# A change to a kernel

A Trainium2 kernel in raw Bass. Each change is traced through the code before it is run; then its result is given, and at the end why.

## The inputs

From the reference program:

~~~python
D_MODEL = 1024
BATCH = 1
SEQ = 256
DEPTH = 2
GRID_W = 64
CTX_LEN = 256
D_FF = ((8 * D_MODEL // 3 + 255) // 256) * 256
HALF_STEP = 0.5
N_MOD = 9
RMS_EPS = 1e-6
NEG_INF = -1e30
CONV_CH = D_MODEL // 4
CONV_K = 3
POOL_CH = D_MODEL // 4
POOL_WINDOWS = (2, 4, 8, 16)
POOL_GROUP = POOL_CH // 4
NA_HEAD_DIM = 64
NA_CH = D_MODEL // 2
NA_HEADS = NA_CH // NA_HEAD_DIM
NA_KH_MAX = 8
NA_KW = 16
NA_QC = 16
NA_KB = NA_QC + NA_KW - 1
D_MIX = CONV_CH + POOL_CH + NA_CH
OFF_B = CONV_CH
OFF_C = 2 * CONV_CH
OFF_P = 3 * CONV_CH
OFF_Q = 3 * CONV_CH + POOL_CH
OFF_K = OFF_Q + NA_CH
OFF_V = OFF_K + NA_CH
D_IN = OFF_V + NA_CH
HEAD_DIM = 64
SWA_Q_HEADS = 8
SWA_KV_HEADS = 2
SWA_WINDOW = 128
SB_HEADS = 8
SB_Q_BLOCK = 128
MOBA_HEADS = 8
MOBA_BLOCK = 256
MOBA_TOPK = 3
MOBA_Q_CHUNK = 16
BRANCH_WIDTH = 512
N_BRANCHES = 3
D_FF_2 = 2816
CONV_WIDTH = 3
ROPE_THETA = 10000.0
D_IN_2 = sum(IN_SIZES)
_drawn_inputs = setup_inputs
def setup_inputs(seed=0):
    out = dict(first_inputs(seed))
    for name, value in second_inputs(seed + 1).items():
        if name != "x":
            out[name + "_2"] = value
    return out
def setup_inputs(seed=0):
    import zlib
    import numpy as np
    out = dict(_drawn_inputs(seed))
    spreads = {}
    factors = {'b_mod': 2.696,
     'norm_g': 3.592,
     'rpb': 8.0,
     'norm_mix_2': 3.762,
     'sinks_2': 7.261,
     'norm_ffn_2': 2.798,
     'conv_b_2': 5.707,
     'norm_final_2': 2.822}
    for name, (base, spread) in spreads.items():
        noise = np.random.default_rng([zlib.crc32(name.encode()), seed]).standard_normal(out[name].shape)
        drawn = base * np.exp(spread * noise) if base else spread * noise
        out[name] = __import__('jax').numpy.asarray(drawn.astype(out[name].dtype))
    for name, factor in factors.items():
        out[name] = (out[name] * factor).astype(out[name].dtype)
    return out
~~~

## The kernel

This version passes the check below. Parts that the changes do not touch are left out, as marked.

~~~python
import concourse.bass as bass
from concourse import mybir
from contextlib import ExitStack
import numpy as np
F32 = mybir.dt.float32
F32R = mybir.dt.float32r
ALU = mybir.AluOpType
ACT = mybir.ActivationFunctionType
AX = mybir.AxisListType
P = 128
D = 1024
KD = D // P
S = 256
DEPTH = 2
DFF = 2816
FT = DFF // P
# ... lines 17 to 22 left out
N_QKV = 30
N_GATE = 24
# ... lines 25 to 38 left out
def constant_table():
    parts = {}
    row = np.arange(P)
    parts["ident"] = np.eye(P)
# ... lines 43 to 69 left out
    at, cols = 0, {}
    for name, a in parts.items():
        cols[name] = (at, at + a.shape[1])
        at += a.shape[1]
    return np.concatenate([a.astype(np.float32) for a in parts.values()], 1), cols
CONSTS, CONST_COLS = constant_table()
FIRST_COLS = CONST_COLS["ident"][1]
class Phase:
    def __init__(self, kind, n, k, width, source, start, **more):
        self.kind, self.n, self.k, self.width, self.source, self.start = kind, n, k, width, source, start
        self.more = more
        self.quads = more.get("quads") is not None
        self.lead = more.get("quads") or 0
        self.stride = 4
def build_program(nc, x, c, ctx, c_ctx, w_mod, b_mod, norm_g, ffn_w_in, ffn_w_out, w_in, conv_w, pool_w,
                  pool_scale, rpb, w_out, final_g, norm_mix_2, w_in_2, b_gate_2, sinks_2, w_branch_2,
                  w_out_2, norm_ffn_2, w_up_2, conv_w_2, conv_b_2, w_down_2, norm_final_2, consts, out):
    K = 1024
    base = 17 * K
    region = {}
    at = base
    for name, size in (("x", 16 * K), ("h", 32 * K), ("g", 40 * K), ("raw", 16 * K), ("hi", 16 * K), ("lo", 16 * K),
                       ("mod", 16 * K), ("bias", 12 * K), ("vt", 9 * K + 256), ("scr", 16 * K)):
        region[name] = at
        at += size
    top = [at]
# ... lines 96 to 101 left out
    X = fixed("X", [P, KD, 512], F32, region["x"])
# ... lines 103 to 106 left out
    U = fixed("U", [P, N_IN, 512], F32, region["g"])
# ... lines 108 to 114 left out
    bias_t = fixed("bias_t", [P, 8, 6, 64], F32, region["bias"])
# ... lines 116 to 119 left out
    piece_home = [region["g"] + 24 * K, region["g"] + 32 * K, region["vt"], region["mod"] + 8 * K, region["scr"], region["bias"]]
# ... lines 121 to 131 left out
    spread_copy = fixed("spread_copy", [P, S], F32, region["bias"] + 10 * K)
# ... lines 133 to 141 left out
    probs = fixed("probs", [P, 2, 2, 512], F32, region["scr"])
    probs_t = fixed("probs_t", [P, 2, 2, 512], F32, region["scr"] + 8 * K)
# ... lines 144 to 151 left out
    k_swap = fixed("k_swap", [P, S], F32, region["bias"] + 8 * K)
    rope_t = fixed("rope_t", [P, 2, S], F32, region["bias"] + 9 * K)
# ... lines 154 to 161 left out
    neg_max = small("neg_max", [P, 16])
# ... lines 163 to 206 left out
        a, b = CONST_COLS[name]
        return const[:, a:b]
    ident, rot, tri = table("ident"), table("rot"), table("tri")
    psum = nc.alloc_psum_tensor("psum", [P, 8, 512], F32)
    bank = [psum[:, b, :] for b in range(8)]
    STAT = bank[4]
# ... lines 213 to 218 stand in the diff
    s_ident = sem("s_ident")
    s_tables = sem("s_tables")
    s_rows_first = sem("s_rows_first")
    s_rows = sem("s_rows")
    s_rows_late = sem("s_rows_late")
    s_tok = [sem(f"s_tok{tb}") for tb in range(4)]
# ... lines 225 to 276 left out
    mix_pe = sem("mix_pe")
# ... lines 278 to 284 left out
    max_done = sem("max_done")
    sink_neg = sem("sink_neg")
    sink_ready = sem("sink_ready")
    exp_done = sem("exp_done")
# ... lines 289 to 291 left out
    pt_copy = sem("pt_copy")
    pv_done = sem("pv_done")
# ... lines 294 to 303 left out
    mix_pool = sem("mix_pool")
# ... lines 305 to 325 left out
    def gemm(kind, n, k, width, source, **more):
# ... lines 327 to 336 left out
        ph.two = width == S and (kind == "glu" or kind == "residual" and more.get("moving") == "g" and not more["stats"])
        ph.p0, ph.c0 = parts[0], copies[0]
# ... lines 339 to 342 left out
        before = [p for what, p in plan if what == "gemm"][-1:]
# ... lines 344 to 351 left out
        if plan and plan[-1][0] == "norm" and plan[-1][1].get("halves"):
            ph.more["halved"] = nm = plan[-1][1]
            nm["next"] = ph
        moving = more.get("moving", "h")
# ... lines 356 to 373 left out
    def norm(kind, **more):
# ... lines 375 to 377 left out
        halves = more.get("halves", False)
# ... lines 379 to 423 left out
    def ffn(width, w1, w2, seg, stats, conv_layer=None, quads_at={}, then_read={}):
        for third, tiles in enumerate(THIRDS):
            gemm("glu" if conv_layer is None else "conv_glu", 2 * tiles, KD, width,
                 pair_source(w1, third), pair=True, layer=conv_layer, third=third, quads=quads_at.get(("glu", third)))
            for read in then_read.get(third, ()):
                plan.append(("mod_read", read))
            gemm("residual", KD, tiles, width, plain_source(w2, 0, third * 8, tiles), seg=seg,
                 stats=stats and third == 2, moving="g", norm_next=n_norm[0], hidden_end=hidden[0],
                 quads=quads_at.get(("residual", third)))
# ... lines 433 to 479 left out
        ffn(S, w_up_2[layer], w_down_2[layer], None, True, conv_layer=layer)
# ... lines 481 to 483 left out
    counts = dict(job=0, masked=0, swa=0, inv=0, pv=0, out=0, vt=0, misc=0, sb=0, rope=0, bias=0)
    all_jobs = []
    def value_step(j, region):
        counts["pv"] += 1
        j["pv"], j["region"], j["out_free"] = counts["pv"], region, counts["out"]
# ... lines 489 to 491 left out
    def new_job(what, pair, qt, layer):
# ... lines 493 to 498 left out
        return dict(n=n, what=what, pair=pair, qt=qt, layer=layer, c0=4 * (n % 4), masked=counts["masked"],
                    swa=counts["swa"], inv=counts["inv"], first=False)
    def add_job(at, j, start, weights, turn, values):
        at(start, "scores", j)
        at(start + weights, "weights", j)
        at(start + turn, "turn", j)
        at(start + values, "values", j)
        if j["what"] != "near" or j["qt"] == 1:
            at(start + values, "out", j)
    IN_TICK = ("values", "sb_values", "weights", "turn", "scores", "sb_scores", "sb_log", "sb_remain", "out", "sb_out",
               "rope_add", "swap", "rope", "turn_v", "bias", "conv_in", "conv_out", "sigmoid", "unit")
    def ordered(ticks):
        return [item for tick in sorted(ticks) for item in sorted(ticks[tick], key=lambda item: IN_TICK.index(item[0]))]
    def block1_items(at_):
        two, layer = at_["streams"] == 2, at_["layer"]
        ticks = {}
        def at(tick, what, arg):
# ... lines 516 to 518 left out
        for q in range(at_["fill"].n):
            parts = at_["fill"].more["widths"][q] // S
            for part in range(parts):
                at(tick, "unit", (q, part, parts))
# ... lines 523 to 525 left out
        for j in range(6):
            at(j // 3, "bias", j)
        for j in range(4):
            at(3 + 2 * j, "turn_v", j)
        jobs = []
        for pair in range(4):
            if two:
                jobs.append(new_job("ctx", pair, 0, layer))
# ... lines 534 to 540 stand in the diff
        items = ordered(ticks)
        last_turn = max(i for i, item in enumerate(items) if item[0] == "turn")
        last_value = max(i for i, item in enumerate(items) if item[0] == "values")
        tail = items[last_turn + 1:last_value]
        steps = [("mix_step", k) for k in Y_ORDER]
        items = items[:last_turn] + [("conv_in", None), ("conv_out", None)] + steps[0:1] + [items[last_turn]] + steps[1:2] + \
            [("pooled", None)] + tail + items[last_value:] + steps[2:]
        at_["jobs"] = jobs
        return items
    def block2_items(at_):
        layer = at_["layer"]
        ticks = {}
        def at(tick, what, arg):
            ticks.setdefault(tick, []).append((what, arg))
        for q in range(at_["fill"].n):
            at(q, "unit", (q, 0, 1))
        for tick, tiles in ((0, (4,)), (1, (0, 1)), (2, (2, 3)), (17, (18, 19)), (20, (22, 23)), (24, (20, 21)), (26, (24, 25))):
            r = dict(tiles=tiles, r=counts["rope"])
            counts["rope"] += 1
            at(tick, "rope", r)
            at(tick + 1, "rope_add", r)
        at(1, "swap", None)
        for tick, j in ((4, 0), (12, 1), (14, 2), (25, 3), (28, 4)):
            at(tick, "turn_v", j)
        jobs = [new_job("swa", pair, 0, layer) for pair in range(4)]
        for m, j in enumerate(jobs):
            add_job(at, j, SWA_FIRST + 2 * m, 1, 3, 4)
        sb = []
        for pair in range(4):
# ... lines 570 to 572 left out
            at(12 + pair, "sb_scores", z)
            at(16 + pair // 2, "sb_log", z)
            at(19 + pair, "sb_remain", z)
            at(21 + pair, "sb_values", z)
            at(21 + pair, "sb_out", z)
        moba = [new_job("moba", pair, 0, layer) for pair in range(4)]
        for m, j in enumerate(moba):
            j["first"] = m == 0
            add_job(at, j, 25 + 4 * m, 2, 3, 4)
        for i, tick in enumerate((42, 44, 48)):
            at(tick, "sigmoid", i)
        at_["jobs"], at_["sb"] = jobs + moba, sb
# ... lines 585 to 587 left out
    for kind, ph in plan:
        if kind != "attend":
            continue
        ph["bias0"] = counts["bias"]
        if ph["block"] == 1:
            counts["bias"] += 6
# ... lines 594 to 598 left out
        ph["pv0"] = counts["pv"]
# ... lines 600 to 618 left out
            elif what == "rope":
                ph["misc_at"]["r", arg["r"]] = counts["misc"]
                for tile in arg["tiles"]:
                    ph["rope_at"][tile] = arg["r"] + 1
                counts["misc"] += 1
        assert done == sorted(done) and seen == sorted(seen)
# ... lines 625 to 630 stand in the diff
                z["log0"] = 3 * ph["sb"][0]["n"]
                z["turned"] = ph["jobs"][2 if z["first"] else 3]["n"] + 1
                z["free_z"] = ph["jobs"][3 if z["pair"] == 3 else 2]["pv"]
                z["free_scores"] = ph["jobs"][3]["n"] + 1
            ph["jobs"][4]["free_z"] = ph["sb"][3]["pv"]
        if ph["block"] == 1:
            ph["pair_out"] = {j["pair"]: j["out"] for j in ph["jobs"] if j["what"] == "near" and j["qt"] == 1}
            for j in ph["jobs"]:
                j["pair_scores"] = 1 + max(i["n"] for i in ph["jobs"] if i["pair"] == j["pair"])
# ... lines 640 to 694 left out
    def stat_width(nm):
        return 512 if nm["kind"] == "double" else nm.get("width", S)
    def moving_wait(ph, k):
        m = ph.more.get("moving", "h")
# ... lines 699 to 712 left out
    def at_least(eng, semaphore, value):
        if isinstance(value, int) and value <= 0:
            return
        eng.wait_ge(semaphore, value)
    def phase_steps(ph):
        return ph.n // ph.stride, ph.n % ph.stride
    def moving_of(ph):
        m = ph.more.get("moving", "h")
        if ph.kind in ("glu",) or (m == "h" and ph.more.get("dst") == "U"):
# ... lines 722 to 732 left out
    def _(sp):
# ... lines 734 to 737 left out
        def sp_tokens():
# ... lines 739 to 742 left out
            for j in range(START_QUADS):
                for p in (2 * j, 2 * j + 1):
                    at_least(sp, quad_pe, p - 5)
# ... lines 746 to 750 left out
        def load(ph, i, u):
# ... lines 752 to 754 left out
            kk, cc = weights.shape[1], weights.shape[2]
            at_least(sp, lo_done, t - 3)
            sp.dma_start(raw[:, slot, 0:kk * cc].rearrange("p (k c) -> p k c", c=cc), weights).then_inc(raw_in[slot], 16)
# ... lines 758 to 793 left out
    def _(act):
        def split_ahead(ph, u, i):
# ... lines 796 to 800 left out
            at_least(act, acc_done, t - 3)
            act.activation(w_hi[:, slot, :], raw[:, slot, :], ACT.Copy).then_inc(hi_done, 1)
# ... lines 803 to 809 left out
        def act_tokens():
            act.activation(warm[:, 0:1], eps[:, 0:1], ACT.Sqrt)
            for tb in range(4):
                act.wait_ge(s_tok[tb], 16)
                at_least(act, tok_sq, tb)
                act.activation(sq[:, :, :].rearrange("p a t -> p (a t)"), tokens_in[:, tb, :], ACT.Square,
                               accum_out=row_sum[:, tb:tb + 1]).then_inc(stat_done if tb == 3 else tok_sq, 1)
        def first_split(t):
# ... lines 818 to 820 left out
            at_least(act, slot_free, t - 3)
            act.activation(w_hi[:, t % SLOTS, :], raw[:, t % SLOTS, :], ACT.Copy).then_inc(hi_done, 1)
# ... lines 823 to 833 left out
        def square_half(nm, s, k):
# ... lines 835 to 840 left out
            act.activation(sq[:, k % 2, s * S:s * S + S], X[:, k, s * S:s * S + S], ACT.Square).then_inc(sq_done, 1)
# ... lines 842 to 845 left out
        def high_half(nm, s, k):
            seg = nm["seg"]
            act.wait_ge(n_mul, nm["a0"] + KD * s + k + 1)
            act.activation(H_hi[:, k, s * S:s * S + S], nm["tile"][:, k, :], ACT.Identity,
                           bias=modv[:, seg, 0, k, s:s + 1]).then_inc(h_hi_done, 1)
# ... lines 851 to 874 left out
        def act_gemm(ph):
            k = ph.kind
            squares = k == "residual" and ph.more["stats"]
            def square_after(f):
# ... lines 879 to 881 left out
                if "ends" in ph.more:
                    square(ph.more["norm_next"], f, src)
                    act.activation(T2[:, f, :], src, ACT.Copy, scale=vec("norm_final", f)).then_inc(final_gain, 1)
                    return
                square(ph.more["norm_next"], f, src, vec("final_g", f) if nm and nm["kind"] == "double" else None)
                if nm:
                    if nm["kind"] == "double":
                        act.wait_ge(gain_done, 1)
                    act.activation(XG_hi[:, f, :], src, ACT.Copy, scale=gain_of(nm, f)).then_inc(xg_hi, 1)
# ... lines 891 to 893 left out
            def step(i, first, last, n_units=ph.stride):
                for u in range(n_units):
# ... lines 896 to 905 left out
                    if k == "glu" and ph.two:
# ... lines 907 to 912 left out
                        if u < 2:
                            at_least(act, acc_free, step_end - ph.stride - 2 + 2 * u)
                        else:
                            at_least(act, g_lo_done, ph.g0 + 2 * i + u - 3)
                        act.activation(dst, bank[b][:, S:2 * S], ACT.Copy).then_inc(part_copied, 1)
                        for e in ((0, 1) if u == 3 else ()):
                            act.wait_ge(acc_free, step_end + 2 * e - 2)
                            act.activation(G_hi[:, 2 * i + e, 0:S], g32[:, e, 0:S], ACT.Copy).then_inc(g_hi_done, 1)
                    elif k == "glu":
                        step_end = ph.start + ph.stride * (i + 1)
                        if v < 2:
                            act.wait_ge(acc_done, t + 1)
                            at_least(act, acc_free, step_end - ph.stride - 2 + 2 * v)
                            act.activation(sil[:, v, 0:width], bank[b][:, 0:width], ACT.Silu).then_inc(silu_done, 1)
                        else:
                            act.wait_ge(acc_free, step_end + 2 * (v - 3))
                            act.activation(G_hi[:, 2 * i + v - 2, 0:width], g32[:, v - 2, 0:width],
                                           ACT.Copy).then_inc(g_hi_done, 1)
                    elif k == "conv_glu":
# ... lines 932 to 944 left out
                        if u < 2:
                            at_least(act, g_mul_done, g - GLU_TILES - 1)
                            dst = sil
                        else:
                            at_least(act, g_lo_done, g - 1)
                            dst = g32
                        act.activation(dst[:, u % 2, 0:S], bank[b][:, 0:S], ACT.Identity,
                                       scale=vec("conv_w_2", (layer * 3 + 2) * 2 * FT + f),
                                       bias=vec("conv_b_2", layer * 2 * FT + f)).then_inc(conv0_done, 1)
                    elif k == "branch" and i == 2 and u > 0:
                        merged_hi(u - 1)
            def merged_hi(u):
                act.wait_ge(merge_step, ph.merge0 + 4 + u + 1)
                for e in range(2):
                    ins = act.activation(H2_hi[:, 2 * u + e, :], merged[:, 2 * u + e, :], ACT.Copy)
# ... lines 960 to 977 left out
        def hidden_hi(ph, i, e):
            act.wait_ge(g_mul_done, ph.gm0 + 2 * i + e + 1)
            act.activation(G2_hi[:, 2 * i + e, :], g32[:, e, 0:S], ACT.Copy).then_inc(g_hi_done, 1)
# ... lines 981 to 983 left out
        def act_norm_stats(nm):
            r, width = nm["r"], nm.get("width", S)
            if nm.get("halves"):
                root_half(nm, 1)
                return
            if nm["kind"] == "first":
                act.wait_ge(tok_sq, 3)
                act.wait_ge(stat_done, 1)
                act.activation(rstd_tok[:, 0:4], row_sum[:, 0:4], ACT.Sqrt, scale=1.0 / D, bias=eps[:, 0:1]).then_inc(rms_done, 1)
# ... lines 993 to 998 left out
            ins = act.activation(rstd_tok[:, 0:width // P], stat_of(nm)[:, 0:width // P], ACT.Sqrt, scale=1.0 / D, bias=eps[:, 0:1])
            if nm["kind"] == "double":
                ins = act.activation(rstd_tok[:, 2:4], rstd_tok[:, 2:4], ACT.Sqrt, scale=1.0 / D, bias=eps2[:, 0:1])
            ins.then_inc(rms_done, 1)
        def act_norm(nm):
            r, width = nm["r"], nm.get("width", S)
            if nm["kind"] == "final":
                act.wait_ge(rstd_done, nm["root0"] + 1)
                for fh in range(2):
                    act.wait_ge(final_t, 2)
                    act.activation(tokens_out[:, 1, fh * 512:fh * 512 + 512], bank[6 + fh][:, :], ACT.Copy,
                                   scale=rstd_tok[:, 1:2]).then_inc(final_copy_act, 1)
                return
            if nm.get("halves"):
# ... lines 1013 to 1017 left out
            if nm["kind"] == "first":
                for k in range(KD):
# ... lines 1020 to 1022 left out
                    act.activation(H_hi[:, k, :], T1[:, k, :], ACT.Copy).then_inc(h_hi_done, 1)
# ... lines 1024 to 1026 left out
            elif nm["kind"] == "mod":
                seg = nm["seg"]
                for k in range(KD):
                    act.wait_ge(n_mul, nm["a0"] + k + 1)
                    act.activation(H_hi[:, k, 0:S], T1[:, k, 0:S], ACT.Identity, bias=modv[:, seg, 0, k, 0:1]) \
                       .then_inc(h_hi_done, 1)
            elif nm["kind"] in ("plain", "double"):
                for k in range(KD):
                    act.wait_ge(n_mul, nm["a0"] + k + 1)
                    act.activation(H2_hi[:, k, :], T2[:, k, :], ACT.Copy).then_inc(h_hi_done, 1)
                    if k == 2 and nm["next"].kind == "store":
                        split_ahead(nm["next"], 1, 0)
        def act_conv(mx):
            layer, w = mx["layer"], mx["streams"] * S
            act.wait_ge(mix_dve, mx["dve0"] + 1)
            for j in range(2):
                act.activation(U[:, 4 + j, 0:w], U[:, j, 0:w], ACT.Copy,
                               scale=vec("conv_w", (layer * 3 + 1) * 2 + j)).then_inc(mix_act, 1)
        def act_pooled(mx):
            layer = mx["layer"]
            for s in range(mx["streams"]):
                act.wait_ge(mix_pe, mx["pe0"] + 2 * s + 2)
                for j in range(2):
                    act.activation(U[:, 6 + j, s * S:s * S + S], bank[4 + s][:, j * S:j * S + S], ACT.Copy,
                                   scale=vec("pool_scale", layer * 2 + j)).then_inc(mix_act, 1)
        def act_unit(at_, q, part, parts, split=True):
# ... lines 1053 to 1055 left out
            if part == parts - 1:
# ... lines 1057 to 1062 left out
                if at_["block"] == 1:
                    act.activation(U[:, f, 0:width], src, ACT.Copy).then_inc(acc_free, 1)
                elif f < N_QKV:
                    act.activation(U2[:, f, :], src, ACT.Copy).then_inc(acc_free, 1)
                else:
                    act.activation(gates[:, f - N_QKV, :], src, ACT.Identity,
                                   bias=vec("b_gate", at_["layer"] * N_GATE + f - N_QKV)).then_inc(acc_free, 1)
        def act_scores(j):
            n, c0, what = j["n"], j["c0"], j["what"]
            act.wait_ge(max_done, n + 1)
            at_least(act, pt_done, n - 1)
            if j["first"]:
                act.wait_ge(pv_done, j["free_z"])
            if what == "near":
                cols = [(0, 512, 0)]
            elif what == "ctx":
                cols = [(0, S, 0), (S, 512, 1)]
            else:
                cols = [(0, P, 0), (P, 384, 1)]
# ... lines 1082 to 1088 stand in the diff
                ins = act.activation(sink_e[:, c0:c0 + 4], sink_e[:, c0:c0 + 4], ACT.Exp)
            ins.then_inc(exp_done, 1)
        def act_turn(j):
            n = j["n"]
# ... lines 1093 to 1099 stand in the diff
            act.activation(sb_e[j][:, :, :], sb_z[:, j, :, :], ACT.Abs).then_inc(sb_log, 1)
            act.wait_ge(sb_log, z["log0"] + 2 * j + 1)
            act.activation(sb_e[j][:, :, :], sb_e[j][:, :, :], ACT.Exp, scale=-1.0).then_inc(sb_log, 1)
        def act_sb_log(z):
            j = z["pair"]
            act.wait_ge(sb_log, z["log0"] + 8 + j)
            act.activation(sb_e[j][:, :, :], sb_e[j][:, :, :], ACT.Ln, bias=ones[:, 0:1]).then_inc(sb_log, 1)
        def act_sb_remain(z):
            z_ = sb_z[:, z["pair"], :, :]
            act.wait_ge(sb_diff, z["n"] + 1)
            act.activation(z_, z_, ACT.Exp).then_inc(sb_weight, 1)
# ... lines 1111 to 1114 left out
        def act_attend(at_):
            split, turned = set(), set()
            for what, arg in at_["items"]:
                if what == "unit":
                    act_unit(at_, *arg, split=arg[0] not in split)
                elif what == "scores":
# ... lines 1121 to 1124 left out
                    if arg["what"] == "swa" and arg["pair"] > 0:
                        last = at_["jobs"][arg["pair"] - 1]
# ... lines 1127 to 1156 left out
    def _(dve):
# ... lines 1158 to 1169 left out
        def dve_tokens():
            for q in range(8):
                tb, h = q // 2, q % 2
                dve.wait_ge(init_t, q + 2)
                dve.tensor_copy(X[:, 4 * h:4 * h + 4, tb * P:tb * P + P], bank[q % 4].rearrange("p (f t) -> p f t", t=P)) \
# ... lines 1175 to 1183 left out
        def piece_rows(p):
            a = p % 2
            dve.wait_ge(quad_pe, p + 1)
            at_least(dve, quad_turned, p - 1)
            dve.tensor_copy(mod_rows[:, 2 * P * a:2 * P * a + 2 * P], bank[5 + a][:, 0:2 * P]).then_inc(quad_rows, 1)
        def piece_sums(p):
# ... lines 1190 to 1192 left out
            dve.tensor_reduce(modv[:, 0, 1 - a, 2 * j:2 * j + 2, :], src, AX.X, ALU.add).then_inc(quad_summed, 1)
        def quad_products(q, u):
            n = 16 * (q - START_QUADS)
            for k in (2 * u, 2 * u + 1):
                if k % 4 == 0:
                    dve.wait_ge(quad_in[k // 4], 16 * (q - START_QUADS + 1))
                if k == 0:
                    at_least(dve, quad_folded, 3 * (q - START_QUADS) - 2)
# ... lines 1201 to 1209 left out
        def quad_reduce(q):
            n = q - START_QUADS
            dve.wait_ge(quad_step, 16 * n + 16)
            dve.tensor_reduce(quad_cols[:, 0, :], quad_acc[:, :, :].rearrange("p s (b c) -> p (s b) c", c=32), AX.X, ALU.add,
# ... lines 1214 to 1252 left out
        def first_norm(nm):
            def spread_pair(j):
                for k in (2 * j, 2 * j + 1):
                    dve.tensor_tensor(T1[:, k, :], X[:, k, :], STAT[:, :], ALU.mult).then_inc(n_mul, 1)
# ... lines 1257 to 1386 left out
        def dve_gemm(ph):
# ... lines 1388 to 1397 left out
            def step(i, first, last, n_units=ph.stride):
# ... lines 1399 to 1401 left out
                for u in range(n_units):
# ... lines 1403 to 1414 left out
                    if k == "glu" and ph.two:
                        dst = (sil if v < 2 else g32)[:, v % 2, 0:S]
                        dve.wait_ge(part_copied, ph.c0 + 4 * i + v + 1)
# ... lines 1418 to 1450 left out
                    elif k == "residual":
# ... lines 1452 to 1456 left out
                        elif ph.two:
                            dve.scalar_tensor_tensor(X[:, f, 0:S], bank[b][:, S:2 * S], modv[:, ph.more["seg"], 2, f, 0:1],
                                                     X[:, f, 0:S], ALU.mult, ALU.add).then_inc(parts_added, 1)
# ... lines 1460 to 1462 left out
                        else:
                            for s in range(width // S):
                                cols = slice(s * S, s * S + S)
                                ins = dve.scalar_tensor_tensor(X[:, f, cols], bank[b][:, cols],
                                                               modv[:, ph.more["seg"], 2, f, s:s + 1], X[:, f, cols],
# ... lines 1468 to 1471 left out
                    elif k == "store" and first and ph.more.get("scale_first"):
# ... lines 1473 to 1512 left out
        def dve_norm_stats(nm):
            r, width = nm["r"], stat_width(nm)
            if nm.get("halves"):
# ... lines 1516 to 1530 left out
            for tb in range(width // P):
                ins = dve.tensor_scalar(rstd_diag[:, tb, :], ident, rstd_tok[:, tb:tb + 1], None, ALU.mult)
            ins.then_inc(diag_done, 1)
        def dve_norm(nm):
            width, kind = nm.get("width", S), nm["kind"]
            if nm.get("halves"):
# ... lines 1537 to 1557 left out
            if kind == "mod":
                dve.wait_ge(mod_ready, 2 * nm["seg"] + 1)
                seg = nm["seg"]
                for k in range(KD + 2):
                    if k < KD:
                        dve.scalar_tensor_tensor(T1[:, k, 0:S], X[:, k, 0:S], modv[:, seg, 1, k, 0:1], STAT[:, 0:S],
# ... lines 1564 to 1568 left out
            else:
                dve.tensor_copy(spread_copy[:, :], spread_of(nm)).then_inc(rs_copied, 1)
                for k in range(KD):
# ... lines 1572 to 1579 left out
                    src = X[:, k, 0:S] if kind == "double" else X2[:, k, :]
                    dve.scalar_tensor_tensor(T2[:, k, :], src, gain_of(nm, k), spread_of(nm), ALU.mult, ALU.mult).then_inc(n_mul, 1)
        def dve_renorm():
            for k in range(KD):
                dve.scalar_tensor_tensor(X2[:, k, :], X[:, k, 0:S], vec("final_g", k), STAT[:, 0:S],
# ... lines 1585 to 1629 left out
        def dve_rope(at_, r):
# ... lines 1631 to 1633 left out
            at_least(dve, rope_dve, r["r"])
# ... lines 1635 to 1647 left out
                dve.tensor_scalar(sink[:, :], sink[:, :], -1.0, None, ALU.mult).then_inc(sink_neg, 1)
                dve.wait_ge(sink_neg, 1)
        def dve_scores(at_, j):
            n, c0, what, pair = j["n"], j["c0"], j["what"], j["pair"]
            dve.wait_ge(sc_done, n + 1)
            if what == "near":
# ... lines 1654 to 1667 stand in the diff
                dve.scalar_tensor_tensor(score2[:, :, 0:384], score2[:, :, 0:384], SCALE, mask, ALU.mult, ALU.add) \
                   .then_inc(mask_done, 1)
                dve.wait_ge(mask_done, j["masked"])
                dve.tensor_reduce(neg_max[:, c0:c0 + 2], score2[:, :, 0:P], AX.X, ALU.max, negate=True)
                ins = dve.tensor_reduce(neg_max[:, c0 + 2:c0 + 4], score2[:, :, P:384], AX.X, ALU.max, negate=True)
                if what == "swa":
# ... lines 1674 to 1676 left out
                    m = neg_max[:, c0:c0 + 4].rearrange("p (s e) -> p s e", e=2)
                    sunk = sink[:, h:h + 2].unsqueeze(1).to_broadcast([P, 2, 2])
                    dve.tensor_tensor(m, m, sunk, ALU.min).then_inc(max_done, 1)
                    dve.wait_ge(max_done, n + 1)
                    dve.tensor_tensor(sink_e[:, c0:c0 + 4].rearrange("p (s e) -> p s e", e=2), m, sunk, ALU.subtract) \
                       .then_inc(sink_ready, 1)
                else:
                    ins.then_inc(max_done, 1)
        def dve_weights(j):
            n, c0, what = j["n"], j["c0"], j["what"]
            ns = 2 if what == "near" else 4
            dve.wait_ge(exp_done, n + 1)
            if what == "swa":
                dve.tensor_tensor(row_sum[:, c0:c0 + 4], row_sum[:, c0:c0 + 4], sink_e[:, c0:c0 + 4], ALU.add) \
                   .then_inc(inv_step, 1)
                dve.wait_ge(inv_step, j["inv"] - 1)
            dve.reciprocal(row_inv[:, c0:c0 + ns], row_sum[:, c0:c0 + ns]).then_inc(inv_step, 1)
# ... lines 1694 to 1700 left out
            for a, b, si in cols:
                for e in range(2):
                    c = c0 + (2 * e + si if what == "ctx" else 2 * si + e)
                    ins = dve.tensor_scalar(probs[:, n % 2, e, a:b], probs[:, n % 2, e, a:b], row_inv[:, c:c + 1], None, ALU.mult)
            ins.then_inc(p_ready, 1)
        def dve_split_out(j, hi, lo):
            src = out_cols(j)
            dve.wait_ge(pv_done, j["pv"])
# ... lines 1709 to 1715 left out
        def dve_sb_scores(z):
# ... lines 1717 to 1721 left out
            dve.scalar_tensor_tensor(sb_z[:, z["pair"], :, :], score2[:, :, 0:384], SCALE, mask, ALU.mult, ALU.add) \
# ... lines 1723 to 1728 left out
        def dve_sb_remain(z):
            z_ = sb_z[:, z["pair"], :, :]
            dve.wait_ge(sb_remain, z["n"] + 1)
            dve.tensor_tensor(z_, z_, turn2[:, :, 0:384], ALU.subtract).then_inc(sb_diff, 1)
        def dve_sb_out(z):
            dve_split_out(z, O_hi[:, 4 + z["pair"], :], O_lo[:, 4 + z["pair"], :])
        def dve_attend(at_):
            for what, arg in at_["items"]:
# ... lines 1737 to 1748 left out
                elif what == "bias":
# ... lines 1750 to 1789 left out
    def _(pool):
# ... lines 1791 to 1810 left out
        def square_sum(r, width):
            nm = norms[r]
            at_least(pool, stat_done, nm["set0"])
# ... lines 1814 to 1819 left out
        def square_sum_halves(nm):
            at_least(pool, stat_done, nm["set0"])
# ... lines 1822 to 1833 left out
        def pool_gemm(ph):
# ... lines 1835 to 1844 left out
            elif k == "residual" and ph.more["stats"]:
                nm = ph.more.get("raw_split")
# ... lines 1847 to 1897 left out
        for kind, ph in plan:
# ... lines 1899 to 1904 left out
            elif kind == "attend":
                if ph["block"] == 1:
                    if ph["layer"] + 1 < DEPTH:
                        pool.wait_ge(max_done, ph["jobs"][-1]["n"] + 1)
# ... lines 1909 to 1916 left out
    def _(pe):
        def pe_vectors(tile):
            pe.transpose(bank[6 + tile][:, 0:P], rows_in[:, tile, :], ident).then_inc(init_t, 1)
# ... lines 1920 to 2017 left out
        def residual_halves(ph):
            nm, kk = ph.more["halves"], ph.k
# ... lines 2020 to 2102 left out
        def raw_units(ph, n, nm):
            kk = ph.k
# ... lines 2105 to 2117 left out
            for k in range(kk - 2, kk):
                pe.wait_ge(xg_lo, nm["x0"] + k + 1)
                for v in range(n):
                    ins = raw_product(v, k)
                    if k == kk - 1:
                        ins.then_inc(acc_done, 1)
        def pe_gemm(ph):
            width, kk = ph.width, ph.k
            m = ph.more.get("moving", "h")
            if ph.kind == "branch":
                pe.wait_ge(o_done, ph.more["outs"])
            def step(i, first, last, n_units=ph.stride):
                raw = ph.more.get("raw_first") if first or ph.kind == "store" else None
# ... lines 2131 to 2136 left out
                for u in range(n_units):
# ... lines 2138 to 2142 left out
                    if "ends" in ph.more:
                        for f in FINAL_TURNS.get(4 * i + u, ()):
# ... lines 2145 to 2148 left out
                    if joint and u == 0:
                        if m == "g":
# ... lines 2151 to 2153 left out
                            order = [(v, k) for v in range(joint) for k in range(kk - 2)] + \
                                    [(v, k) for k in range(kk - 2, kk) for v in range(joint)]
                        else:
                            at_least(pe, acc_free, ph.start - (1 if m == "merged" else 0))
                            order = [(v, k) for k in range(kk) for v in range(joint)]
                        for v, k in order:
# ... lines 2160 to 2169 left out
                            else:
                                pe.matmul(o, wh, xh[:, k, 0:width], start=k == 0, stop=False)
                                pe.matmul(o, wl, xh[:, k, 0:width], start=False, stop=False)
                                ins = pe.matmul(o, wh, xl[:, k, 0:width], start=False, stop=k == kk - 1)
                            if k == kk - 1:
# ... lines 2175 to 2189 left out
                    at_least(pe, acc_free, value)
                    if ph.kind == "branch":
                        for half in range(2):
                            for k in range(kk):
# ... lines 2194 to 2198 left out
                                ins = pe.matmul(o, wh, xl[:, 4 * i + k, :], start=False, stop=k == kk - 1)
                    elif m == "y":
                        for k in range(kk):
                            ins = y_product(ph, bank[b], b_w, k, k == 0, k == kk - 1)
                    else:
                        for k in range(kk):
# ... lines 2205 to 2213 left out
                            ins = pe.matmul(o, wh, xl[:, k, 0:width], start=False, stop=k == kk - 1)
# ... lines 2215 to 2262 left out
        def final_turn(f):
# ... lines 2264 to 2266 left out
            for tb in range(2):
                ins = pe.transpose(bank[4 + 2 * tb + f // 4][:, f % 4 * P:f % 4 * P + P], T2[:, f, tb * P:tb * P + P], ident)
            if f >= KD - 2:
                ins.then_inc(final_t, 1)
        def spare(n):
            for _ in range(n):
                pe.matmul(bank[7][:, 0:S], ident, const[:, 0:S], start=True, stop=True)
# ... lines 2274 to 2286 left out
        def pe_norm_stats(nm):
            if "next" not in nm:
# ... lines 2289 to 2294 left out
                if nm["kind"] == "first":
                    pe.wait_ge(c_ready, 1)
                    piece_products(0)
                    pe.matmul(bank[4][:, 0:S], ident, const[:, 0:FIRST_COLS].unsqueeze(1).to_broadcast([P, 2, P]), start=True, stop=True)
                    piece_products(1)
                else:
                    pe_stats(nm)
                pe_spread(nm)
        def pe_pooled(at_):
            mx = at_["mixed"]
            pe.wait_ge(s_small, 16 + 64 * (mx["layer"] + 1))
            pe.wait_ge(exp_done, at_["jobs"][-1]["n"] + 1)
            for s in range(mx["streams"]):
                pe.wait_ge(mix_pool, mx["q_pool"][s])
                for j in range(2):
                    pe.matmul(bank[4 + s][:, j * S:j * S + S], pool_bd[:, j, :], pool_c[:, s, j, :], start=True, stop=True) \
                      .then_inc(mix_pe, 1)
        def pe_mix_step(at_, k):
            ph, mx = at_["after"], at_["mixed"]
            if k >= 4:
                pe.wait_ge(o_done, at_["pair_out"][k - 4])
# ... lines 2316 to 2347 left out
        def pe_turn_v(at_, j):
# ... lines 2349 to 2351 left out
            at_least(pe, misc_read, at_["misc_at"]["v", j])
            col = 0
            for tile in tiles:
                for tb in range(4 if at_["block"] == 1 else 2):
                    ins = pe.transpose(MISC[:, col:col + P], src[:, tile, tb * P:tb * P + P], ident)
                    col += P
            ins.then_inc(vt_t, 1)
        def pe_rope(at_, r):
            w, t0 = len(r["tiles"]), r["tiles"][0]
            pe.wait_ge(acc_free, max(stored(at_, r["tiles"][-1]), at_["fill"].start))
            at_least(pe, misc_read, at_["misc_at"]["r", r["r"]])
# ... lines 2363 to 2369 stand in the diff
                pe.wait_ge(rope_dve, max(at_["rope_at"][pair], at_["rope_at"][4]))
                pe.wait_ge(k_swap_done, j["layer"] + 1)
            else:
                pe.wait_ge(rope_dve, max(at_["rope_at"][18 + pair], at_["rope_at"][22 + pair]))
            if what == "near":
                segs = [(j["qt"] * P, 0, 512, 0)]
# ... lines 2376 to 2379 left out
            for q0, a, b, k0 in segs:
                for e in range(2):
                    rows_ = slice(HD * e, HD * e + HD)
                    if at_["block"] == 1:
                        q, kk = U[rows_, 8 + pair, q0:q0 + P], U[rows_, 12 + pair, k0:k0 + b - a]
                    elif what == "swa":
                        q = U2[rows_, pair, q0:q0 + P]
# ... lines 2387 to 2398 stand in the diff
                cols = [0, S, P, S + P]
            else:
# ... lines 2401 to 2407 stand in the diff
            pe.wait_ge(pt_copy, n + 1)
            at_least(pe, o_done, j["out_free"])
            o = out_cols(j)
            if what == "near":
                q = j["qt"] * P
                steps = [(pair * 512 + kb * P, kb * P, kb * P + P, q, q + P) for kb in range(4)]
# ... lines 2414 to 2423 left out
            for i, (v0, a, b, q0, q1) in enumerate(steps):
                for e in range(2):
                    v = v0 + HD * (pair // 2 if what == "swa" else e)
                    ins = pe.matmul(o[HD * e:HD * e + HD, q0:q1], vt[:, v:v + HD], probs_t[:, n % 2, e, a:b],
                                    start=i == 0, stop=i == len(steps) - 1)
            ins.then_inc(pv_done, 1)
        def pe_sb_scores(at_, z):
            j = z["pair"]
            pe.wait_ge(acc_free, max(stored(at_, 6 + j), stored(at_, 10 + j)))
            if z["first"]:
                pe.wait_ge(exp_done, z["free_scores"])
            else:
                pe.wait_ge(sb_scaled, z["n"])
            for a, b, k0, q0 in ((0, S, 0, 0), (S, 384, P, P)):
                for e in range(2):
                    rows_ = slice(HD * e, HD * e + HD)
                    ins = pe.matmul(score2[:, e, a:b], U2[rows_, 10 + j, k0:k0 + P], U2[rows_, 6 + j, q0:q0 + b - a],
                                    start=True, stop=True)
            ins.then_inc(sb_scores, 1)
        def pe_sb_remain(at_, z):
            pe.wait_ge(sb_soft, z["n"] + 1)
            if z["first"]:
                pe.wait_ge(pt_copy, z["free_scores"])
            else:
                pe.wait_ge(sb_diff, z["n"])
            for e in range(2):
                x_ = sb_e[z["pair"]][:, e, :]
                pe.matmul(turn2[:, e, 0:S], tri, x_[:, 0:S], start=True, stop=False)
                pe.matmul(turn2[:, e, P:S], ones[:, :], x_[:, S:384], start=False, stop=True)
                ins = pe.matmul(turn2[:, e, S:384], tri, x_[:, S:384], start=True, stop=True)
            ins.then_inc(sb_remain, 1)
        def pe_sb_values(at_, z):
            j = z["pair"]
            pe.wait_ge(sb_weight, z["n"] + 1)
            at_least(pe, o_done, z["out_free"])
# ... lines 2459 to 2520 left out
~~~

## The check

Each version is built for the chip and then run in the instruction-level simulator with its race detector on. The run must end, and the outputs must be finite and agree with the reference within bounds. A version can fail by a data race, a semaphore race, a deadlock, NaN or inf, wrong values, a read of memory that it has not written, or a refusal by the build. The simulator fills memory that was never written with NaN and refuses most reads of bytes that still belong to an earlier tile.

## Change 1, to the kernel above

~~~diff
--- before.py
+++ after.py
@@ -213,6 +213,10 @@
     STATS = [bank[4], bank[6]]
     MISC, OUT = bank[2], bank[3]
     score2, turn2 = psum[:, 4:6, :], psum[:, 6:8, :]
+    def score_of(j):
+        return psum[:, 4 + 2 * (j["n"] % 2):6 + 2 * (j["n"] % 2), :] if j.get("paired") else score2
+    def turn_of(j):
+        return psum[:, 4 + 2 * (j["n"] % 2):6 + 2 * (j["n"] % 2), :] if j.get("paired") else turn2
     def sem(name):
         return nc.alloc_semaphore(name)
     raw_in = [sem(f"raw_in{slot}") for slot in range(SLOTS)]
@@ -534,7 +538,8 @@
             jobs += [new_job("near", pair, qt, layer) for qt in range(2)]
         for m, j in enumerate(jobs):
             if two:
-                add_job(at, j, 2 * m, 1, 3, 4)
+                j["paired"] = True
+                add_job(at, j, 2 + 4 * (m // 2), 1 + m % 2, 3, 4)
             else:
                 late = m < 7
                 add_job(at, j, 2 + 12 * m // 7, 1, 2 + late, 3 + late)
@@ -625,6 +630,8 @@
         ph["outs"] = counts["out"]
         for j in ph["jobs"]:
             all_jobs.append(j)
+            if j.get("paired") and j["n"] % 2 == 0:
+                j["pv"] += 1
             j["free_t"] = all_jobs[j["n"] - 2]["pv"] if j["n"] > 1 else 0
         if ph["block"] == 2:
             for z in ph["sb"]:
@@ -1082,7 +1089,7 @@
             for a, b, si in cols:
                 for e in range(2):
                     c = c0 + (2 * e + si if what == "ctx" else 2 * si + e)
-                    ins = act.activation(probs[:, n % 2, e, a:b], score2[:, e, a:b], ACT.Exp, bias=neg_max[:, c:c + 1],
+                    ins = act.activation(probs[:, n % 2, e, a:b], score_of(j)[:, e, a:b], ACT.Exp, bias=neg_max[:, c:c + 1],
                                          accum_out=row_sum[:, c:c + 1])
             if what == "swa":
                 act.wait_ge(sink_ready, j["swa"])
@@ -1093,7 +1100,7 @@
             w = 512 if j["what"] in ("near", "ctx") else 384
             act.wait_ge(pt_done, n + 1)
             at_least(act, pv_done, j["free_t"])
-            act.activation(probs_t[:, n % 2, :, 0:w], turn2[:, :, 0:w], ACT.Copy).then_inc(pt_copy, 1)
+            act.activation(probs_t[:, n % 2, :, 0:w], turn_of(j)[:, :, 0:w], ACT.Copy).then_inc(pt_copy, 1)
         def act_sb_scores(z):
             j, n = z["pair"], z["n"]
             act.wait_ge(sb_scaled, n + 1)
@@ -1654,14 +1661,14 @@
                 rr = 2 - 2 * j["qt"]
                 if pair == 0:
                     dve.wait_ge(bias_done, at_["bias0"] + 6)
-                dve.tensor_tensor(score2[:, :, 0:S].rearrange("p e (r k) -> p e r k", k=64),
-                                  score2[:, :, 0:S].rearrange("p e (r k) -> p e r k", k=64),
+                dve.tensor_tensor(score_of(j)[:, :, 0:S].rearrange("p e (r k) -> p e r k", k=64),
+                                  score_of(j)[:, :, 0:S].rearrange("p e (r k) -> p e r k", k=64),
                                   mirrored(bias_t[:, 2 * pair:2 * pair + 2, rr:rr + 4, :]),
                                   ALU.add).then_inc(mask_done, 1)
                 dve.wait_ge(mask_done, j["masked"])
-                dve.tensor_reduce(neg_max[:, c0:c0 + 2], score2, AX.X, ALU.max, negate=True).then_inc(max_done, 1)
+                dve.tensor_reduce(neg_max[:, c0:c0 + 2], score_of(j), AX.X, ALU.max, negate=True).then_inc(max_done, 1)
             elif what == "ctx":
-                dve.tensor_reduce(neg_max[:, c0:c0 + 4], psum[:, 4:6, :].rearrange("p e (s t) -> p (e s) t", t=S), AX.X, ALU.max,
+                dve.tensor_reduce(neg_max[:, c0:c0 + 4], score_of(j).rearrange("p e (s t) -> p (e s) t", t=S), AX.X, ALU.max,
                                   negate=True).then_inc(max_done, 1)
             else:
                 mask = table("m_band" if what == "swa" else "m_causal").unsqueeze(1).to_broadcast([P, 2, 384])
@@ -2363,7 +2370,12 @@
             pe.matmul(MISC[:, 0:w * S], rot, U2[:, t0:t0 + w, :], start=True, stop=True).then_inc(rope_pe, 1)
         def pe_scores(at_, j):
             n, pair, what = j["n"], j["pair"], j["what"]
-            at_least(pe, exp_done, n)
+            if j.get("paired"):
+                at_least(pe, pt_copy, n - 1)
+            else:
+                at_least(pe, exp_done, n)
+                if all_jobs[n - 1].get("paired"):
+                    pe.wait_ge(pt_copy, n)
             if at_["block"] == 1:
                 pe.wait_ge(acc_free, stored(at_, 8 + pair))
             elif what == "swa":
@@ -2387,12 +2399,13 @@
                         kk = (U2[rows_, 4, 0:b - a] if pair // 2 == e else k_swap[rows_, 0:b - a])
                     else:
                         q, kk = U2[rows_, 18 + pair, q0:q0 + P], U2[rows_, 22 + pair, 0:b - a]
-                    ins = pe.matmul(score2[:, e, a:b], q, kk, start=True, stop=True)
+                    ins = pe.matmul(score_of(j)[:, e, a:b], q, kk, start=True, stop=True)
             ins.then_inc(sc_done, 1)
         def pe_turn(at_, j):
             n, what = j["n"], j["what"]
             pe.wait_ge(p_ready, n + 1)
-            at_least(pe, pt_copy, n)
+            if not j.get("paired"):
+                at_least(pe, pt_copy, n)
             if what == "near":
                 cols = [0, P, 2 * P, 3 * P]
             elif what == "ctx":
@@ -2401,7 +2414,7 @@
                 cols = [0, P, 2 * P]
             for e in range(2):
                 for i, c in enumerate(cols):
-                    ins = pe.transpose(turn2[:, e, i * P:i * P + P], probs[:, n % 2, e, c:c + P], ident)
+                    ins = pe.transpose(turn_of(j)[:, e, i * P:i * P + P], probs[:, n % 2, e, c:c + P], ident)
             ins.then_inc(pt_done, 1)
         def pe_values(at_, j):
             n, pair, what = j["n"], j["pair"], j["what"]
~~~

### Trace

1. Hunks in order.
   - `score_of`/`turn_of`: a paired job takes banks 4-5 (even `n`) or 6-7 (odd `n`) for both scores and transposes.
   - `block1_items`: with two streams, jobs become `paired`, start at `2 + 4 * (m // 2)`, with weights at +1 or +2, turn at +3, values at +4.
   - `j["pv"] += 1` for even paired jobs, ahead of `free_t`.
   - ACT exp and ACT copy read through the new views.
   - DVE bias add and max use `score_of(j)`.
   - `pe_scores`: `pt_copy >= n - 1` when paired. Otherwise the old wait, plus `pt_copy >= n` after a paired job.
   - `pe_turn`: the `pt_copy` wait is dropped for paired jobs, and the transposes go to `turn_of(j)`.

2. Schedule. Twelve jobs (ctx, near, near for four pairs). The first two-stream attend is taken to have n = 0..11, since the printed lines show no earlier job. Jobs 0,1 have scores at tick 2, weights at 3 and 4, turn at 5, values at 6. Jobs 4,5 have scores at 10, turn at 13, values at 14. Jobs 10,11 have scores at 22, weights at 23 and 24, turn at 25, values at 26. `IN_TICK` puts values before scores, so at tick 6 PE does values 0, values 1, scores 2, scores 3.

3. Does a score write overtake a transpose copy? Job 2 writes banks 4-5 after `pt_copy >= 1`, the copy of job 0. Job 3 writes banks 6-7 after `pt_copy >= 2`. Job 10 needs 9, the copy of job 8. Those copies sit at an earlier tick than the scores, so there is no wait cycle. Closed by `at_least(pe, pt_copy, n - 1)`.

4. Does a transpose overwrite scores still being read? `pe_turn` waits `p_ready >= n + 1`. DVE raises that after `dve.wait_ge(exp_done, n + 1)`, and exp follows `max_done`. All readers of job n's scores are finished, so the dropped `pt_copy` wait is not needed between jobs: n-1 has the other banks and n-2 is covered by step 3.

5. `probs[n % 2]`: `at_least(act, pt_done, n - 1)` covers job n-2's transposes. `probs_t[n % 2]`: job 2 waits `pv_done >= free_t`, now 2 instead of 1. PE has issued values 1 at tick 6, ahead of turn 2 at tick 9, so the larger count is reachable.

6. Why the larger `pv`? Out of job 0 is a DVE read of an output region, at tick 6 after both values. Waiting for count 2 keeps that read from meeting values 1 if both share the output bank. Job 2 waits for 4, job 6 for 8, job 8 for 10. If `out_free` is the running count at the values item, PE's next pair waits for those reads. The lines that fill it are partly left out, but nothing printed contradicts this.

7. First use of banks 6-7. Job 1's scores now write there with a vacuous `pt_copy >= 0`. Could a norm still be reading `STATS[1]`, bank 6? `pe.wait_ge(acc_free, stored(at_, 8 + pair))` needs a stored projection whose moving operand is the normalized stream, so the norm's reads precede it. No conflict appears here.

8. Leaving the paired set: an unpaired job 12 waits `exp_done >= 12` and `pt_copy >= 12`, so banks 4-7 are drained. Operands are legal: PE writes PSUM, ACT and DVE read it, and one matmul stays within 512 columns of one bank.

9. Other users of banks 4-7 during the attend: `pe_pooled` writes `bank[4 + s]`, so banks 4 and 5 with two streams. Its printed waits are `s_small`, `exp_done >= jobs[-1]["n"] + 1 = 12`, and `mix_pool`. Before the change banks 4-5 held scores only, so the last exp released them. Now they also hold the transposes of job 10, and `act_turn(10)` reads them into `probs_t`.

10. Is that copy ahead of the pooled matmuls? `turn 10` and `turn 11` are adjacent in tick 25, and `last_turn` is the index of turn 11. PE's list becomes: turn 10, first mix step, turn 11, second mix step, pooled, tail (with values 10), values 11. Values 10 waits `pt_copy >= 11`, but only after pooled. Turn 11 waits `p_ready >= 12`, which comes from exp 11 and weights 11 at tick 24, before ACT reaches the copy of job 10. `exp_done >= 12` likewise precedes that copy on ACT. The old `at_least(pe, pt_copy, n)` in turn 11 would have demanded `pt_copy >= 11`, exactly the missing edge. The diff removes it.

11. Could another wait supply the order? `mix_pool` comes from pooling whose lines are left out. The mix steps' waits are partly left out, as is `Y_ORDER`. A step with `k >= 4` waits `o_done` of its pair; for pairs 0 to 2 that is possible before job 10's copy. A convolution step would wait on results that may follow `act_conv`, which ACT would run after turn 10, and that would order the copy by ACT's queue. The printed lines do not show which steps come first.

12. Effect without such an edge: PE finishes transposes 10, raises `pt_done` 11, and ACT begins copying 1024 columns from banks 4-5. PE meanwhile can reach pooled and write the same banks. The Trainium skill's PSUM page states that a TensorE write and a ScalarE access to one bank and quadrant at once raise a collision, and its rule is to semaphore-guard PSUM by bank and quadrant. Besides the conflict, transposed weights could be replaced by pooled sums.

13. `act_pooled` reads banks 4-5 after `mix_pe` and is queued after `act_turn(11)`, so that later side is ordered.

14. Weighing: the pair rotation itself closes, and no deadlock or uninitialized read appears. The open place is pooled's write to banks 4-5 against ACT's copy of job 10, for which no printed wait remains. The forecast is a data race, with doubt left by the hidden mix-step and pooling waits.

Verdict before the run: it fails with a data race (chance of passing: 30 in 100).

### Result

The version failed with a data race.

~~~text
PsumBankConflict: PSUM bank conflict (core 0): PE WRITE(psum) and the earlier Activation READ(psum) both use PSUM bank 4, partitions 0-31, and nothing orders them: the earlier instruction is Activation instruction #245 and engine PE is only synchronized with Activation instructions through #244.
Prior Instruction I-2642 : ACT Activation wait:S[pv_done]>=10 out=[dt.float32@probs_t_93_set:[[2048, 128], [1, 1024]]] in=[dt.float32@psum_set+2048:[[4096, 128], [1, 1024]], 0, 1, 0] func=ActivationFunctionType.Copy  update:S[pt_copy]++1
Current Instruction I-16820 :  PE Matmult wait:S[mix_pool]>=12 out=[dt.float32@psum_set+2048:[[4096, 128], [1, 256]]] in=[dt.float32@pool_c_57_set:[[1024, 128], [1, 256]], dt.float32@pool_bd_119_set:[[256, 128], [1, 128]]] start_tensor_calc=True stop_tensor_calc=True tile_size=(128, 128) tile_position=(0, 0)  update:S[mix_pe]++1
~~~

## Trying a fix

Step 10 found it. Activation #245 is job 10's `probs_t` copy, updating `pt_copy` after `pv_done >= 10`; PE is synchronized only through #244. The pooled matmul behind `mix_pool >= 12` writes bank 4. `pe_pooled` must wait for that copy itself, which leaves paired `pe_turn` free.

~~~diff
--- before.py
+++ after.py
@@ -2312,4 +2312,5 @@
             pe.wait_ge(s_small, 16 + 64 * (mx["layer"] + 1))
             pe.wait_ge(exp_done, at_["jobs"][-1]["n"] + 1)
+            pe.wait_ge(pt_copy, at_["jobs"][-1]["n"])
             for s in range(mx["streams"]):
                 pe.wait_ge(mix_pool, mx["q_pool"][s])
~~~

In the paired attend the wait is `pt_copy >= 11`, so job 10's copy has left banks 4-5 before either pooled stream writes. That copy needs transposes 10 and `pv_done >= 10`, both issued by PE earlier, so no cycle appears. In the unpaired attend the previous job's copy was already awaited. The remaining doubt is a second fault in the output region or in the left-out mix waits, which the first one may have hidden. Chance of passing: 82 in 100.

The patched version passed the check.

The passing run confirms that the wait supplies the missing order, though it was not run on a chip. The patch cures the fault and keeps the change whole; only the overlap of pooled matmuls with job 10's copy goes. In the unpaired attend the wait adds nothing, since `pe_turn` asks for the same count. "`pe_pooled` must wait for that copy itself" is too strong: the old wait in turn 11 would order it too.

## Why change 1 failed

The deciding rule is the Trainium skill's PSUM page: two engines on one bank and quadrant need a semaphore between them. The passing kernel kept transposes in `turn2`, banks 6-7, so the last `exp_done` sufficed for banks 4-5. A chip can raise `PSUM_COLLISION` and return wrong weights if the two overlap (not run).

The trace in hindsight. The cause was reached. Step 10 decided it, and step 9 had found the writer in banks 4 and 5. One point of step 10 holds by tick only: it puts `p_ready` at 12 before job 10's copy, but no wait orders the two; what counts is that `p_ready` does not depend on the copy.

Recounted: scores at ticks 2, 6, 10 and 22, turn of jobs 10 and 11 at 25, `free_t` 2 for job 2, and `pv` 4, 8 and 10 for jobs 2, 6 and 8 all hold.

Step 11 left open whether mix steps or `mix_pool`, partly in left-out lines, supplied the edge. The message settles that they do not. Step 2 assumed n = 0 to 11; the wait of 10 in the message agrees. Step 6 rested partly on the left-out filling of `out_free`. The pass of the patched version shows no second fault behind the first.

To carry over. When scores and transposes come to share rotating PSUM banks, recheck every later access to those banks by another engine: a wait for the last exp no longer covers the copy of the transposes, and dropping a wait on the copy count can remove the edge that remained.
